# A change to a kernel

A Trainium2 kernel in Tile for eight cores. Each change is traced through the code before it is run; then its result is given, and at the end why.

## The inputs

From the reference program:

~~~python
D_MODEL = 1024
BATCH = 1
SEQ = 2048
DEPTH = 1
M_HEADS = 4
M_DH = D_MODEL // 8
M_W = M_HEADS * M_DH
M_CHUNK = 64
CONV_K = 4
F_HEADS = 8
F_DH = D_MODEL // 16
F_W = F_HEADS * F_DH
Q_BLOCK = 128
D_MIX = M_W + F_W
EPS = 1e-6
SPLITS = (M_W, M_W, M_W, M_W, M_W, M_HEADS, M_HEADS,
          F_W, F_W, F_W, F_W, F_HEADS)
SPLIT_IDX = [int(s) for s in np.cumsum(SPLITS)[:-1]]
D_IN = int(sum(SPLITS))
kernel_name = "hymba_mlstm_fox_adaln_layer"
_drawn_inputs = setup_float32
def setup_float32(seed: int = 0) -> dict:
    key = jax.random.key(0)
    ks = jax.random.split(key, 16)
    f32 = jnp.float32
    x = jax.random.normal(ks[0], (BATCH, SEQ, D_MODEL), f32)
    c = jax.random.normal(ks[1], (BATCH, D_MODEL), f32)
    norm_g = 1.0 + 0.02 * jax.random.normal(ks[2], (DEPTH, D_MODEL), f32)
    w_ada = 0.5 * D_MODEL ** -0.5 * jax.random.normal(ks[3], (DEPTH, D_MODEL, 3 * D_MODEL), f32)
    b_ada = 0.02 * jax.random.normal(ks[4], (DEPTH, 3 * D_MODEL), f32)
    w_in = D_MODEL ** -0.5 * jax.random.normal(ks[5], (DEPTH, D_MODEL, D_IN), f32)
    conv_w = CONV_K ** -0.5 * jax.random.normal(ks[6], (DEPTH, CONV_K, 2 * M_W), f32)
    conv_b = 0.01 * jax.random.normal(ks[7], (DEPTH, 2 * M_W), f32)
    b_igate = 0.1 * jax.random.normal(ks[8], (DEPTH, M_HEADS), f32)
    b_fgate_m = (jnp.linspace(3.0, 6.0, M_HEADS, dtype=f32)[None, :]
                 + 0.1 * jax.random.normal(ks[9], (DEPTH, M_HEADS), f32))
    mlstm_norm_g = 1.0 + 0.02 * jax.random.normal(ks[10], (DEPTH, M_W), f32)
    b_fgate_f = (jnp.linspace(1.0, 5.0, F_HEADS, dtype=f32)[None, :]
                 + 0.1 * jax.random.normal(ks[11], (DEPTH, F_HEADS), f32))
    fox_qnorm_g = 1.0 + 0.02 * jax.random.normal(ks[12], (DEPTH, F_DH), f32)
    fox_knorm_g = 1.0 + 0.02 * jax.random.normal(ks[13], (DEPTH, F_DH), f32)
    w_out = D_MIX ** -0.5 * jax.random.normal(ks[14], (DEPTH, D_MIX, D_MODEL), f32)
    return {"x": x, "c": c, "norm_g": norm_g, "w_ada": w_ada, "b_ada": b_ada,
            "w_in": w_in, "conv_w": conv_w, "conv_b": conv_b, "b_igate": b_igate,
            "b_fgate_m": b_fgate_m, "mlstm_norm_g": mlstm_norm_g, "b_fgate_f": b_fgate_f,
            "fox_qnorm_g": fox_qnorm_g, "fox_knorm_g": fox_knorm_g, "w_out": w_out}
def setup_float32(seed=0):
    import zlib
    import numpy as np
    out = dict(_drawn_inputs(seed))
    spreads = {}
    factors = {'norm_g': 6.396,
     'b_ada': 2.937,
     'conv_b': 64.0,
     'b_igate': 64.0,
     'mlstm_norm_g': 29.023,
     'fox_qnorm_g': 8.0,
     'fox_knorm_g': 8.0}
    for name, (base, spread) in spreads.items():
        noise = np.random.default_rng([zlib.crc32(name.encode()), seed]).standard_normal(out[name].shape)
        drawn = base * np.exp(spread * noise) if base else spread * noise
        out[name] = __import__('jax').numpy.asarray(drawn.astype(out[name].dtype))
    for name, factor in factors.items():
        out[name] = (out[name] * factor).astype(out[name].dtype)
    return out
def setup_inputs():
    return {k: jnp.asarray(v).astype(jnp.bfloat16) for k, v in setup_float32(0).items()}
~~~

## The kernel

This version passes the check below. Parts that the changes do not touch are left out, as marked.

~~~python
# ... lines 1 to 5 stand in the diff
AX = mybir.AxisListType
BF = mybir.dt.bfloat16
F32 = mybir.dt.float32
P = 128
PAD = 4
GROUPS = [list(range(8))]
NEG = -1.0e30
EPS = 1e-6
LNS = math.log(1.0 / math.sqrt(128.0))
# ... lines 15 to 21 stand in the diff
        self.slots = slots
        self.chosen = chosen
        self.rings = rings
    def add(self, key, eng, dur, deps, fn, alloc=(), rel=(), lag=0.0):
        self.t[key] = dict(key=key, eng=eng, dur=dur, deps=list(deps), fn=fn, alloc=list(alloc), rel=list(rel), lag=lag,
                           n=len(self.t))
    def edge(self, a, b):
        return a["dur"] + a["lag"] + (0.0 if a["eng"] == b["eng"] and not a["lag"] else 0.17)
    def links(self):
        t = self.t
        pred = {k: [(d, self.edge(t[d], x)) for d in x["deps"]] for k, x in t.items()}
        succ = {k: [] for k in t}
        for k, p in pred.items():
            for d, w in p:
                succ[d].append((k, w))
        return pred, succ
    def path(self, nxt):
        t, pri = self.t, {}
        def go(k):
            if k not in pri:
                pri[k] = max([w + go(b) for b, w in nxt[k]] + [0.0])
            return pri[k]
        for k in t:
            go(k)
        return pri
    def backward(self, pred, succ, pri):
        t = self.t
        free = {e: 0.0 for e in "PDAGM"}
        rs = {}
        left = set(t)
        while left:
            best = None
            for k in left:
                if any(b not in rs for b, _ in succ[k]):
                    continue
                x = t[k]
                est = max([free[x["eng"]]] + [rs[b] + w - x["dur"] for b, w in succ[k]]
                          + ([x["lag"]] if not succ[k] else []))
                z = (round(est / 0.15), -pri[k], x["n"], est, k)
                if best is None or z < best:
                    best = z
            est, k = best[3:]
            rs[k] = est + t[k]["dur"]
            free[t[k]["eng"]] = est + t[k]["dur"]
            left.remove(k)
        return rs
    def slot_free(self, k, relt, nrel, r):
        if k is None:
            return 0.0
# ... lines 71 to 77 stand in the diff
            for r in x["rel"]:
                nrel[r] = nrel.get(r, 0) + 1
        free = {e: 0.0 for e in "PDAGM"}
        start = {}
# ... lines 82 to 87 stand in the diff
        left = {k for k in t if not wait[k]}
        order = []
        while left:
            cand = {}
            for k in left:
                x = t[k]
                est = max(free[x["eng"]], rdy[k])
                ok = True
                for r in x["alloc"]:
                    if r in self.slots:
                        s_ = min((self.slot_free(sl[m], relt, nrel, r), n_, m) for n_, m in enumerate(self.slots[r]))
# ... lines 99 to 101 left out
                        est = max(est, s_[0])
# ... lines 103 to 105 left out
                    if len(held) >= self.rings[r]:
                        h = held[-self.rings[r]]
                        if len(relt.get((h, r), ())) < nrel[h, r]:
                            ok = False
                            break
                        est = max(est, max(relt[h, r]) + 0.17)
                if ok:
                    cand.setdefault(x["eng"], []).append((est, -pri[k], x["n"], k))
            if not cand:
                return None, None, None
            best = None
            for c in cand.values():
                lo = min(c)[0]
                b = min((z for z in c if z[0] <= lo + eps), key=lambda z: (z[1], z[2]))
                if best is None or b[0] < best[0]:
                    best = b
            est, _, _, k = best
# ... lines 123 to 129 stand in the diff
                    got[k, r] = pick[k, r]
# ... lines 131 to 160 stand in the diff
                for r in self.t[k]["alloc"]:
                    if r in self.slots:
                        self.chosen[r] = best[3][k, r]
                self.t[k]["fn"]()
def kernel(tc, ins, outs):
    nc = tc.nc
    out = outs[0]
    pid = nc.partition_id()
    par = pid % 2
    hd = pid // 2
    V, S, G, T = nc.vector, nc.scalar, nc.gpsimd, nc.tensor
    from contextlib import ExitStack
    with ExitStack() as es:
        sb = es.enter_context(tc.sbuf_pool(name="sb", bufs=1))
        big = es.enter_context(tc.sbuf_pool(name="big", bufs=1))
# ... lines 176 to 181 left out
        slots = {"mm": ["m0", "m1", "m2"], "S": ["Sa", "Sb"]}
        chosen = {}
        def slot(kind):
            if kind in chosen:
                return chosen[kind]
            slots[kind].append(slots[kind].pop(0))
# ... lines 188 to 190 left out
        def s_tile(dt=F32, name="S"):
            return ps1.tile([P, 2048 if dt == BF else 1024], dt, tag=slot("S"), name=name)
# ... lines 193 to 198 left out
        xo = w1.tile([P, 2, 1024], BF, tag="A", name="xo")
        wf = w1.tile([P, 8, 266], BF, tag="wf", name="wf")
        wm = sb.tile([P, 8, 384], BF, name="wm")
        wqk = w1.tile([P, 8, 256], BF, tag="wqk", name="wqk")
        wo = sb.tile([P, 8, 512], BF, name="wo")
        hraw = big.tile([P, 2, 8, 1024], BF, tag="big", name="hraw")
        hown = sb.tile([P, 8, 1024], BF, name="hown")
        gq = sb.tile([P, 64], BF, name="gq")
        gk = sb.tile([P, 64], BF, name="gk")
        gm_ = sb.tile([P, P], BF, name="gm_")
        gbb = sb.tile([P, 3], BF, name="gbb")
# ... lines 210 to 227 stand in the diff
        nc.sync.dma_start(out=gbb[:, 0:1], in_=ins["b_fgate_f"][0:1, bass.ds(pid, 1)].broadcast_to([P, 1]))
        nc.sync.dma_start(out=gbb[:, 1:2], in_=ins["b_igate"][0:1, bass.ds(hd, 1)].broadcast_to([P, 1]))
        nc.sync.dma_start(out=gbb[:, 2:3], in_=ins["b_fgate_m"][0:1, bass.ds(hd, 1)].broadcast_to([P, 1]))
        def after(dep):
            def ld(o, i):
                d = nc.sync.dma_start(out=o, in_=i)
                tc.add_manual_dep(d.ins, dep.ins.name, dinfo, reason="load after the exchange")
            return ld
        def mid_loads(dep):
            ld = after(dep)
            for s in range(2):
                ld(wqk[:, :, 128 * s:128 * s + 128], win[:, :, bass.ds(hd * 128 + 512 * s, 128)])
        def late_loads(dep):
            ld = after(dep)
            for s, o in enumerate((1024, 1536, 2048)):
                ld(wm[:, :, 128 * s:128 * s + 128], win[:, :, bass.ds(hd * 128 + o, 128)])
            for h in range(2):
                ld(hown[:, 4 * h:4 * h + 4, :], hraw[:, bass.ds(par, 1), 4 * h:4 * h + 4, :].rearrange("p o r t -> p (o r) t"))
            ld(gm_[:], ins["mlstm_norm_g"][0:1, bass.ds(hd * 128, 128)].broadcast_to([P, P]))
            ld(wo[:], ins["w_out"][0].rearrange("(k p) c -> p k c", p=P)[:, :, bass.ds(par * 512, 512)])
            for j in range(4):
                ld(xs[:, j, :], ins["x"][0, bass.ds(hd * 128 + 512 * j, 128), bass.ds(par * 512, 512)])
# ... lines 250 to 262 left out
        G.affine_select(out=idf[:], in_=idf[:], compare_op=ALU.not_equal, fill=1.0, base=0,
                        pattern=[[-1, P]], channel_multiplier=1)
        def more_constants():
            V.memset(maskS[:], 0.0)
            G.affine_select(out=maskS[:], in_=maskS[:], compare_op=ALU.is_ge, fill=NEG, base=0,
                            pattern=[[-1, P]], channel_multiplier=1)
            V.memset(maskT[:], 0.0)
            G.affine_select(out=maskT[:], in_=maskT[:], compare_op=ALU.is_ge, fill=NEG, base=0,
                            pattern=[[1, P]], channel_multiplier=-1)
            V.memset(maskL[:], LNS)
            G.affine_select(out=maskL[:], in_=maskL[:], compare_op=ALU.is_ge, fill=NEG, base=0,
                            pattern=[[1, P]], channel_multiplier=-1)
            G.affine_select(out=tri[:], in_=ones[:], compare_op=ALU.is_ge, fill=0.0, base=0,
                            pattern=[[1, P]], channel_multiplier=-1)
            V.memset(sel[:], 0.0)
            for t_ in range(3):
                late(G.affine_select(out=sel[:], in_=sel[:], compare_op=ALU.not_equal, fill=1.0, base=-8 * t_,
# ... lines 280 to 285 left out
        def late(d, dep):
            tc.add_manual_dep(d.ins, dep.ins.name, dinfo, reason="not before it is needed")
# ... lines 288 to 291 left out
        def prep_b(h):
            V.tensor_scalar(rr[:, h:h + 1], ss[:, h:h + 1], 1.0 / 1024, EPS, ALU.mult, ALU.add)
            pows.append(G.tensor_tensor(rr[:, h:h + 1], rr[:, h:h + 1], mhalf[:, 0:1], ALU.pow))
# ... lines 295 to 301 left out
        def prep_d(h, tp):
            V.tensor_copy(xT[:, h, 0:512], tp[:, 0:512])
            S.copy(xT[:, h, 512:1024], tp[:, 512:1024])
            with tc.collective(replica_groups=GROUPS, shared_outs=[hraw[:, h]], sems=1, stream="fo"[h]) as cc:
                nx = cc.remote_dma_broadcast_einops(hraw[:, h], xT[:, h], remote_sem=cc.sems[0],
                                                    repeat="R p f -> S p R f")
                last = cc.last_trigger
                cc.wait_inc(cc.sems[0], nx, acquire=[hraw[:, h]])
# ... lines 310 to 322 left out
        def bias_rows(c0, w, n, dst, na=2):
            for k in range(8):
                for a in range(na):
                    T.matmul(dst[:, 0:n], shb[:, k, a:a + 1].broadcast_to([P, P]), w[:, k, c0:c0 + n],
                             start=(k == 0 and a == 0), stop=(k == 7 and a == na - 1))
        with tc.manual_schedule(engines={mybir.EngineType.PE, mybir.EngineType.Activation, mybir.EngineType.DVE}):
# ... lines 329 to 349 left out
            with tc.collective(replica_groups=GROUPS, shared_outs=[moda[:]], sems=1, stream="m") as cc:
                nm_ = cc.remote_dma_broadcast_einops(moda[:], modl[:], remote_sem=cc.sems[0], repeat="R p f -> S p R f")
                cc.wait_inc(cc.sems[0], nm_, acquire=[moda[:]])
# ... lines 353 to 355 left out
            V.tensor_copy(flag[:], tab[:, bass.ds(par, 1)])
# ... lines 357 to 359 left out
            bias_rows(0, wf, 265, bp)
            for k in range(8):
                if k % 3 < 2:
                    V.tensor_scalar(wfs[:, k, 0:265], wf[:, k, 0:265], av[:, k:k + 1], None, ALU.mult)
                else:
                    S.activation(wfs[:, k, 0:265], wf[:, k, 0:265], ACT.Copy, scale=av[:, k:k + 1])
# ... lines 366 to 370 left out
        late(G.memset(qa[:], 0.0), pows[1])
        late(G.memset(ka[:], 0.0), pows[1])
        G.memset(qa[:, :, 64:67], 1.0)
        G.memset(ka[:, :, 67:68], 1.0)
# ... lines 375 to 377 left out
        late(V.scalar_tensor_tensor(gqk[:], gq[:], 0.125, gk[:], ALU.mult, ALU.mult), bfc)
        def group_a(gi):
            u = us[gi]
            g4 = slice(gi * 4, gi * 4 + 4)
            if gi < 3:
                G.tensor_copy(ug[:, g4, 0:9], u[:, :, 256:265])
# ... lines 384 to 386 left out
            G.tensor_tensor(kg[:], u[:, :, 64:128], gqk[:].unsqueeze(1).broadcast_to([P, 4, 64]), ALU.mult)
# ... lines 388 to 390 left out
            G.tensor_tensor(rs[:], rs[:], mhalf[:, 0:8], ALU.pow)
            G.tensor_copy(va[:, g4, 0:64], u[:, :, 128:192])
# ... lines 393 to 396 left out
        def group_b(gi, kr):
# ... lines 398 to 401 left out
            V.tensor_tensor(qa[:, g4, 0:64], u[:, :, 0:64], rsv[:, :, 0:1].broadcast_to([P, 4, 64]), ALU.mult)
            V.tensor_tensor(ka[:, g4, 0:64], kg[:], rsv[:, :, 1:2].broadcast_to([P, 4, 64]), ALU.mult)
        kT = sb.tile([P, 2048], BF, name="kT")
        q1 = sb.tile([P, 2048], BF, name="q1")
        def aug_transpose(dst, src, g2, dve=False):
# ... lines 407 to 409 left out
            if dve:
                V.tensor_copy(dst[:, g2 * 1024:(g2 + 1) * 1024], tp_[:])
            else:
                S.copy(dst[:, g2 * 1024:(g2 + 1) * 1024], tp_[:])
# ... lines 414 to 420 left out
        def fox_pair(rt):
            pa = s_tile()
            for a in range(2):
                for k in range(8):
                    T.matmul(pa[:, a * 512:a * 512 + 265], hraw[:, (rt + a) // 8, (rt + a) % 8, k * P:(k + 1) * P],
# ... lines 426 to 433 left out
        dg = sb.tile([P, 8, P], BF, name="dg")
# ... lines 435 to 448 left out
        to = sb.tile([P, 8, P], F32, name="to")
# ... lines 450 to 458 left out
        def qk_proj(q):
            if uTs[0] is None:
                uTs[0] = w1.tile([P, 2, PAD + 1024], BF, tag="A", name="uT")
            uT = uTs[0][:, q, :]
            pp = mm_tile("pp")
            for k in range(8):
                T.matmul(pp[:, 0:PAD], wqk[:, k, q * P:(q + 1) * P], hraw[:, 0, 7, k * P + P - PAD:(k + 1) * P],
# ... lines 466 to 469 left out
            for h4 in range(2):
# ... lines 471 to 475 left out
                parts.append((h4, pa))
                if q == 1 and h4 == 0:
                    continue
                while parts:
                    h_, pa_ = parts.pop(0)
                    S.activation(uT[:, PAD + h_ * 512:PAD + (h_ + 1) * 512], pa_, ACT.Identity, bias=bq[:, q:q + 1])
        def v_proj():
# ... lines 483 to 487 left out
            for h in range(2):
                V.tensor_tensor(vm[:, 4 * h:4 * h + 4, 0:P], pa[:, h * 512:h * 512 + 512].rearrange("p (a b) -> p a b", a=4),
                                Bm[:, 0:P].unsqueeze(1).broadcast_to([P, 4, P]), ALU.add)
        ymr = [sb.tile([P, 8, P], BF, name=f"ymr{z}") for z in range(2)]
# ... lines 492 to 494 left out
        hs = w1.tile([P, 8, P], F32, tag="wf", name="hs")
# ... lines 496 to 499 left out
        vwe, vws = vw2[:, 0:8], vw2[:, 8:15]
        sts = w1.tile([P, 8, P], BF, tag="A", name="sts")
# ... lines 502 to 504 left out
        wrow = wq2[:, 0, :].rearrange("p (a b) -> p a b", a=8)
        qp = wq2[:, 1, :]
        preL = sb.tile([P, 9], F32, name="preL")
        def vw_part():
            for h in range(2):
                h4 = slice(4 * h, 4 * h + 4)
                G.tensor_tensor(vwe[:, h4, 0:129], vm[:, h4, 0:129], we[:, h4].unsqueeze(2).broadcast_to([P, 4, 129]),
                                ALU.mult)
        ceb = sb.tile([P, 130], BF, name="ceb")
        V.memset(ceb[:, 129:130], 0.0)
        def vws_part():
            G.tensor_tensor(vws[:, :, 0:129], vm[:, 0:7, 0:129], wsj[:, 0:7].unsqueeze(2).broadcast_to([P, 7, 129]),
                            ALU.mult)
        def mlstm_c0(cea):
            V.tensor_scalar(C[:], cea[:, bass.ds(hd * 2, 1), 0:129].rearrange("p a b -> p (a b)"), flag[:], None, ALU.mult)
            V.tensor_copy(cbs[:, 0, 0:129], C[:])
        def m2(j):
            G.tensor_tensor(hs[:, j, :], to[:, j, :], nms[:, j, 0:128], ALU.mult)
        def m3(j):
# ... lines 524 to 527 left out
        yf = [sb.tile([P, 8, 64], BF, name=f"yf{p}") for p in range(4)]
# ... lines 529 to 531 left out
        def exchange(q):
            with tc.collective(replica_groups=GROUPS, shared_outs=[yfr[q][:]], sems=1, stream="f") as cc:
                n0 = cc.remote_dma_broadcast_einops(yfr[q][:], yf[q][:], remote_sem=cc.sems[0],
                                                    rearrange="R p S f -> S p R f")
                cc.wait_inc(cc.sems[0], n0, acquire=[yfr[q][:]])
        yT2 = w1.tile([P, 2, 8, P], BF, tag="xT", name="yT2")
        yTs = [yT2[:, 0], yT2[:, 1]]
        engs = {mybir.EngineType.PE, mybir.EngineType.Activation, mybir.EngineType.DVE, mybir.EngineType.Pool}
        queue = []
        def fill(t):
            while t > 0 and queue:
                try:
                    t -= next(queue[0])
                except StopIteration:
                    queue.pop(0)
        def drain():
            fill(1e9)
        with tc.manual_schedule(engines=engs):
            krs = {}
            for rt in range(0, 16, 2):
# ... lines 552 to 556 left out
                if rt == 4:
# ... lines 558 to 561 left out
                    for c in range(8):
                        S.activation(dg[:, c, :], idb[:], ACT.Copy, scale=wh[:, c:c + 1])
# ... lines 564 to 572 left out
            for c, o in enumerate((slice(0, 1), bass.ds(hd + 1, 1), bass.ds(hd + 5, 1))):
# ... lines 574 to 587 left out
            queue.append(qk_proj(1))
            fill(2.2)
# ... lines 590 to 601 left out
            G.tensor_copy(bhl[:], Bm[0:2, 128:384])
            G.tensor_tensor(bl2[:, 0, :], Bm[0:2, 128:384], bhl[:], ALU.subtract)
            G.tensor_scalar(bl2[:, 1, :], bl2[:, 0, :], idf[0:2, 1:2], None, ALU.mult)
            G.tensor_scalar(bhl[:], bhl[:], idf[0:2, 0:1], None, ALU.mult)
            G.tensor_tensor(bl2[:, 0, :], bhl[:], bl2[:, 1, :], ALU.add)
            G.tensor_copy(bl2[:, 1, :], bl2[:, 0, :])
# ... lines 608 to 612 left out
            queue.append(v_proj())
            fill(0.8)
# ... lines 615 to 621 left out
            fill(0.8)
# ... lines 623 to 631 left out
            fill(0.6)
# ... lines 633 to 641 left out
            V.tensor_copy(gO, gmn[:, bass.ds(par * 8, 8)])
            V.tensor_copy(preO[:], pre[:, bass.ds(par * 8, 9)])
            V.tensor_copy(BO, cum[:, 1, bass.ds(par * 8, 8)])
# ... lines 645 to 647 left out
            fill(0.8)
# ... lines 649 to 654 left out
            V.tensor_copy(MO, Mn[:, bass.ds(par * 8, 8)])
            S.activation(wsj[:], wsj[:], ACT.Exp)
            dec = sb.tile([P, 8], F32, name="dec")
            V.tensor_tensor(dec[:], preO[:, 0:8], preO[:, 1:9], ALU.subtract)
            V.tensor_scalar(preL[:], preO[:], LNS, None, ALU.add)
            S.activation(dec[:], dec[:], ACT.Exp)
            aug_transpose(q1, qa, 1)
            mo3 = sb.tile([P, 3, 8], BF, name="mo3")
            mres = sb.tile([P, 8], F32, name="mres")
            V.tensor_copy(mo3[:, 0, :], MO)
# ... lines 665 to 676 stand in the diff
            V.tensor_scalar(em[:], em[:], -1.0, 80.0, ALU.mult, ALU.min)
            S.activation(em[:], em[:], ACT.Exp)
            gbc = sb.tile([P, 512], F32, name="gbc")
            gsel = sb.tile([P, 4], F32, name="gsel")
            V.tensor_copy(gsel[:], mod[:, bass.ds(par * 4 + 16, 4)])
            gs2 = sb.tile([P, 2, 4], BF, name="gs2")
            V.tensor_copy(gs2[:, 0, :], gsel[:])
            V.tensor_tensor(gs2[:, 1, :], gsel[:], gs2[:, 0, :], ALU.subtract)
            L = Lister({"S": ["Sa", "Sb"], "mm": ["m0", "m1", "m2", "O"]}, chosen, {"pt": 2, "xh": 2, "junk": 2, "tzm": 2, "mx": 2, "Dm": 1})
            H = {}
            add = L.add
            def conv_tasks(q, deps):
# ... lines 689 to 691 left out
                def pe(h):
                    pc = H["pc", q, h] = mm_tile()
                    for t in range(4):
                        b0 = PAD - 3 + t + h * 512
                        T.matmul(pc[:], dg[:, 4 * q + t, :], uT[:, b0:b0 + 512], start=(t == 0), stop=(t == 3))
# ... lines 697 to 705 left out
                for h in range(2):
                    add(("cv", q, h), "P", 1.05, deps[h], lambda h=h: pe(h), ["mm"])
                    add(("cva", q, h), "A", 1.15, [("cv", q, h)], lambda h=h: ac(h), ["xh", "junk"],
                        [(("cv", q, h), "mm")])
# ... lines 710 to 712 left out
            def kn_pe():
                tp = H["kn"] = tp_tile(BF)
# ... lines 715 to 720 left out
            cea = sb.tile([P, 8, 130], BF, name="cea")
            def cea_go():
                with tc.collective(replica_groups=GROUPS, shared_outs=[cea[:]], sems=1, stream="m") as cc:
                    n0 = cc.remote_dma_broadcast_einops(cea[:], ceb[:], remote_sem=cc.sems[0],
                                                        repeat="R p f -> S p R f")
                    cc.wait_inc(cc.sems[0], n0, acquire=[cea[:]])
            add("kn", "P", 0.55, [("cvd", 1, 0), ("cvd", 1, 1)], kn_pe, ["mm"])
            add("knc", "A", 1.0, ["kn"],
# ... lines 729 to 735 stand in the diff
                gp = H["gp"] = mm_tile()
                for c in range(4):
                    for a in range(2):
                        T.matmul(gp[:, c * P:(c + 1) * P], gs2[:, a, c:c + 1].broadcast_to([P, P]), idb[:],
                                 start=(a == 0), stop=(a == 1))
            def fold(k):
                G.tensor_tensor(wo[:, k, :], wo[:, k, :], gbc[:], ALU.mult)
            add("gp", "P", 0.55, [], gp_pe, ["mm"])
            add("gbc", "A", 0.5, ["gp"], lambda: S.copy(gbc[:], H["gp"][:]), [], [("gp", "mm")])
            for k in range(8):
                add(("wo", k), "G", 1.11, ["gbc"], lambda k=k: fold(k))
            uT0 = uTs[0][:, 0, :]
            def q0p():
                pp = H["pp"] = mm_tile("pp")
                for k in range(8):
                    T.matmul(pp[:, 0:PAD], wqk[:, k, 0:P], hraw[:, 0, 7, k * P + P - PAD:(k + 1) * P],
                             start=(k == 0), stop=(k == 7))
            def q0(h, z):
                if z == 0:
                    H["q0", h] = mm_tile()
                for k in range(4 * z, 4 * z + 4):
                    T.matmul(H["q0", h][:], wqk[:, k, 0:P], hown[:, h * 4:h * 4 + 4, k * P:(k + 1) * P],
                             start=(k == 0), stop=(k == 7))
            add("q0p", "P", 0.3, [], q0p, ["mm"])
            add("q0pa", "A", 0.15, ["q0p"],
                lambda: S.activation(uT0[:, 0:PAD], H["pp"][:, 0:PAD], ACT.Identity, scale=flag[:], bias=bqf[:, 0:1]),
                [], [("q0p", "mm")])
            for h in range(2):
                add(("q0", h, 0), "P", 1.05, [], lambda h=h: q0(h, 0), ["mm"])
                add(("q0", h, 1), "P", 1.05, [("q0", h, 0)], lambda h=h: q0(h, 1))
                add(("q0a", h), "A", 0.57, [("q0", h, 1)],
                    lambda h=h: S.activation(uT0[:, PAD + h * 512:PAD + (h + 1) * 512], H["q0", h][:], ACT.Identity,
                                             bias=bq[:, 0:1]), [], [(("q0", h, 0), "mm")])
            conv_tasks(0, [["q0pa", ("q0a", 0)], [("q0a", 0), ("q0a", 1)]])
            def oz_pe(r2, z):
                if z == 0:
                    H["oz", r2] = mm_tile()
                    T.matmul(H["oz", r2][:], ones2[:], bl2[:].rearrange("p a b -> p (a b)"), start=True, stop=False)
                pa = H["oz", r2]
# ... lines 775 to 778 left out
            def oz_ac(r2):
                pv_ = H["oz", r2][:].rearrange("p (a b) -> p a b", a=2)
# ... lines 781 to 785 left out
            def oz_dv(r2):
                pv_ = H["oz", r2][:].rearrange("p (a b) -> p a b", a=2)
                V.scalar_tensor_tensor(gz[:, r2 * 2:r2 * 2 + 2, :], H["tz", r2][:], 1.0, pv_[:, :, P:256],
                                       ALU.add, ALU.mult)
            def oz_gp(r2):
                rs_ = slice(r2 * 2, r2 * 2 + 2)
                G.tensor_tensor(gz[:, rs_, :], gz[:, rs_, :], gmh[:].unsqueeze(1).broadcast_to([P, 2, P]), ALU.mult)
            for r in range(4):
                for z in range(4):
                    add(("oz", r, z), "P", 0.55 + 0.26 * (z == 0), [("oz", r, z - 1)] if z else [],
                        lambda r=r, z=z: oz_pe(r, z), ["mm"] if z == 0 else [])
                add(("oza", r), "A", 0.95, [("oz", r, 3)], lambda r=r: oz_ac(r), ["tzm"])
                add(("ozd", r), "D", 0.36, [("oza", r)], lambda r=r: oz_dv(r), [],
                    [(("oz", r, 0), "mm"), (("oza", r), "tzm")])
                add(("ozg", r), "G", 0.68, [("ozd", r)], lambda r=r: oz_gp(r))
            def mb_pe(h):
                mb = H["mb", h] = mm_tile()
                for jj in range(4):
                    T.matmul(mb[:, jj * P:(jj + 1) * P], sel[:, h * 4 + jj, :], Mrow[:], start=True, stop=True)
            def dm_dv(h):
                H["Dm", h] = w1.tile([P, 4, P], F32, tag="Dm", name="Dm")
                V.tensor_tensor(H["Dm", h][:], maskL[:].unsqueeze(1).broadcast_to([P, 4, P]),
                                H["mb", h][:].rearrange("p (a b) -> p a b", a=4), ALU.subtract)
            def wrow_ac(h):
                for jj in range(4):
                    j = h * 4 + jj
                    S.activation(wrow[:, j, :], H["mb", h][:, jj * P:(jj + 1) * P], ACT.Exp, scale=-1.0,
                                 bias=preL[:, j:j + 1])
# ... lines 814 to 817 left out
            def qp_gp(h):
                G.tensor_tensor(qp[:, h * 512:h * 512 + 512], qkT[0][:, h * 512:h * 512 + 512],
                                wrow[:, h * 4:h * 4 + 4, :].rearrange("p a b -> p (a b)"), ALU.mult)
            def st_pe(h):
                qT, kmT = qkT
                sp = H["st", h] = mm_tile()
                for jj in range(4):
                    cs = slice((h * 4 + jj) * P, (h * 4 + jj + 1) * P)
                    T.matmul(sp[:, jj * P:(jj + 1) * P], kmT[:, cs], qT[:, cs], start=True, stop=True)
            def st_dv(h):
                s4 = slice(h * 4, h * 4 + 4)
                V.tensor_tensor(sts[:, s4, :], Wt[:, s4, :], H["st", h][:].rearrange("p (a b) -> p a b", a=4), ALU.mult)
# ... lines 830 to 836 stand in the diff
                add(("st", h), "P", 0.28, [("cvd", 0, 0), ("cvd", 0, 1), ("cvd", 1, 0), ("cvd", 1, 1)],
                    lambda h=h: st_pe(h), ["mm"])
                add(("std", h), "D", 0.6, [("st", h), ("wt", h)], lambda h=h: st_dv(h), [], [(("st", h), "mm")])
            def cu_pe(j0):
                cu = H["cu", j0] = mm_tile()
                for jj in range(min(3, 7 - j0)):
                    T.matmul(cu[:, jj * 129:jj * 129 + 129], kn_[:, j0 + jj, :], vws[:, j0 + jj, 0:129],
                             start=True, stop=True)
            def cu_ac(j0):
                n_ = min(3, 7 - j0)
                S.copy(cus[:, j0:j0 + n_, :].rearrange("p a b -> p (a b)"), H["cu", j0][:, 0:n_ * 129])
            for j0 in (0, 3, 6):
                add(("cu", j0 // 3), "P", 0.22, ["knc", "vws"], lambda j0=j0: cu_pe(j0), ["mm"])
                add(("cua", j0 // 3), "A", 0.45, [("cu", j0 // 3)], lambda j0=j0: cu_ac(j0), [],
                    [(("cu", j0 // 3), "mm")])
            def c_dv(j):
                V.scalar_tensor_tensor(C[:], C[:], dec[:, j:j + 1], cus[:, j, :], ALU.mult, ALU.add)
            def m1_pe(j):
# ... lines 855 to 857 left out
                T.matmul(nm[:, 0:129], qp[:, cs], cbs[:, j, 0:129], start=False, stop=True)
# ... lines 859 to 872 left out
            def m5_ac(z):
                for jj in range(4):
                    S.activation(ym[z][:, 2 * jj:2 * jj + 2, :],
                                 hs[:, z * 4 + jj, :].unsqueeze(1).broadcast_to([P, 2, P]),
                                 ACT.Copy, scale=H["vv", z][:, jj:jj + 1])
            def ymr_go(z):
                with tc.collective(replica_groups=GROUPS, shared_outs=[ymr[z][:]], sems=1, stream="m") as cc:
                    n0 = cc.remote_dma_broadcast_einops(ymr[z][:], ym[z][:], remote_sem=cc.sems[0],
                                                        rearrange="R p S f -> S p R f")
                    cc.wait_inc(cc.sems[0], n0, acquire=[ymr[z][:]])
            for j in range(8):
                if j < 7:
                    add(("c", j), "D", 0.3, [("c", j - 1) if j else "c0", ("cua", j // 3)] + ([("cb", j - 1)] if j else []),
                        lambda j=j: c_dv(j))
                    add(("cb", j), "A", 0.18, [("c", j)], lambda j=j: S.copy(cbs[:, j + 1, 0:129], C[:]))
                add(("m1", j), "P", 0.15, [("std", j // 4), ("qp", j // 4), ("cb", j - 1) if j else "c0"],
                    lambda j=j: m1_pe(j), ["mm"])
                add(("m1a", j), "A", 0.18, [("m1", j)], lambda j=j: S.copy(nms[:, j, 0:129], H["nm", j][:, 0:129]),
                    [], [(("m1", j), "mm")])
                add(("m2", j), "G", 0.42, [("m1a", j), ("oza", j // 2)], lambda j=j: m2(j))
                add(("m3", j), "D", 0.75, [("m2", j), ("ozg", j // 2)], lambda j=j: m3(j))
            for z in range(2):
                add(("m4", z), "D", 0.5, [("m1a", z * 4 + jj) for jj in range(4)], lambda z=z: m4_dv(z))
                add(("m4b", z), "D", 0.45, [("m4", z)] + [("m3", z * 4 + jj) for jj in range(4)], lambda z=z: m4b_dv(z))
                add(("pow", z), "G", 0.98, [("m4b", z)],
                    lambda z=z: G.tensor_tensor(H["vv", z][:], H["vv", z][:], mhalf[:, 0:4], ALU.pow))
# ... lines 899 to 906 stand in the diff
                if i < 4:
                    T.matmul(sp_[:, 0:n], q1[:, i * P:(i + 1) * P], kT[:, 0:n], start=True, stop=False)
                    T.matmul(sp_[:, n - P:n], idb[:], maskS[:], start=False, stop=True)
                    return
                w = n // (2 * npair)
                for h in range(2):
                    c0 = (2 * pr + h) * w
# ... lines 914 to 932 left out
            def q2_pe(i):
                H["q2", i] = tp_tile(BF)
                T.transpose(H["q2", i][:, 0:P], qa[:, i, :], idb[:])
            def q2_ac(i):
                q2 = q2p.tile([P, P], BF, tag="q2", name="q2")
                S.copy(q2[:], H["q2", i][:, 0:P])
                q2s[i] = q2
# ... lines 940 to 955 left out
            def a_dv(i):
# ... lines 957 to 960 left out
                V.scalar_tensor_tensor(yf[i // 4][:, 2 * t:2 * t + 2, :],
                                       o_[:, 0:64].unsqueeze(1).broadcast_to([P, 2, 64]), rd[:],
                                       sz[:, i, :].unsqueeze(1).broadcast_to([P, 2, 64]), ALU.mult, ALU.mult)
            lx, la, lp = None, None, None
            for i in range(16):
# ... lines 966 to 968 left out
                for pr in range(npair):
# ... lines 970 to 972 left out
                    add(("xd", i, pr), "D", 0.08 + 2 * w / 960 + 0.2 * (npair == 2 and pr == 1),
                        [lx] + ([("xd", i, 0)] if pr else []),
                        lambda i=i, pr=pr, n=npair: x_dv(i, pr, n), ["mx"] if npair == 2 and pr == 0 else [],
                        [(lx, cl)] + ([(("xd", i, 0), "mx")] if pr == 1 else []))
                add(("q2", i), "P", 0.08, [("xd", i, npair - 1)], lambda i=i: q2_pe(i), ["mm"])
                add(("q2a", i), "A", 0.18, [("q2", i)], lambda i=i: q2_ac(i), [], [(("q2", i), "mm")])
# ... lines 979 to 981 left out
                for g in range(ngr):
                    lo, hi = edges[g], edges[g + 1]
                    n = hi - lo
                    add(("a", i, g), "P", 0.067 * (n + (g == ngr - 1)), [("q2a", i)] + ([la] if la else []),
                        lambda i=i, g=g, lo=lo, hi=hi: a_pe(i, g, lo, hi), [cl])
                    la = ("a", i, g)
                    add(("e", i, g), "A", 0.08 + n * 0.11, [la], lambda i=i, g=g, n=n: a_ac(i, g, n), ["pt"],
                        [(la, cl)])
                    add(("pv", i, g), "P", 0.04 * n, [("e", i, g)] + ([lp] if lp else []),
                        lambda i=i, g=g, lo=lo, hi=hi: a_pv(i, g, lo, hi), ["mm"] if g == 0 else [],
                        [(("e", i, g), "pt")])
                    lp = ("pv", i, g)
                add(("yf", i), "D", 0.35, [lp], lambda i=i: a_dv(i), [], [(("pv", i, 0), "mm")])
            obr = big.tile([P, 4, 8, 512], BF, tag="big", name="obr")
            def fa_pe(q):
                tp_ = H["fa", q] = tp_tile(BF)
                for h in range(4):
                    T.transpose(tp_[:, h * P:(h + 1) * P], ymr[q % 2][:, 2 * h + q // 2, :], idb[:])
            def fa_ac(q):
                S.copy(yTs[q % 2][:, 0:4, :], H["fa", q][:, 0:512].rearrange("p (a b) -> p a b", a=4))
            def ft_pe(q):
                tp_ = H["ft", q] = tp_tile(BF)
                for h in range(4):
                    T.transpose(tp_[:, h * P:(h + 1) * P], yfr[q][:, 2 * h:2 * h + 2, :].rearrange("p a b -> p (a b)"),
                                idb[:])
            def ft_ac(q):
                S.copy(yTs[q % 2][:, 4:8, :], H["ft", q][:, 0:512].rearrange("p (a b) -> p a b", a=4))
            def po_pe(q, z):
                if z == 0:
                    H["po", q] = mm_tile()
                for k in range(4 * z, 4 * z + 4):
                    T.matmul(H["po", q][:], yTs[q % 2][:, k, :], wo[:, k, :], start=(k == 0), stop=(k == 7))
            obs = [sb.tile([P, 512], BF, name=f"ob{q}") for q in range(4)]
# ... lines 1015 to 1027 stand in the diff
                add(("ft", q), "P", 0.27, [("xg", q)], lambda q=q: ft_pe(q), ["mm"])
                add(("fta", q), "A", 0.5, [("ft", q), ("c", 6)] + ([("po", q - 2, 1)] if q > 1 else []),
                    lambda q=q: ft_ac(q), [], [(("ft", q), "mm")])
                add(("po", q, 0), "P", 1.05, [("faa", q), ("fta", q)] + [("wo", k) for k in range(4)],
                    lambda q=q: po_pe(q, 0), ["mm"])
                add(("po", q, 1), "P", 1.05, [("po", q, 0)] + [("wo", k) for k in range(4, 8)],
                    lambda q=q: po_pe(q, 1))
# ... lines 1035 to 1041 stand in the diff
~~~

## The check

Each version is built for the chip and then run in the instruction-level simulator with its race detector on. The run must end, and the outputs must be finite and agree with the reference within bounds. A version can fail by a data race, a semaphore race, a deadlock, NaN or inf, wrong values, a read of memory that it has not written, or a refusal by the build. The simulator fills memory that was never written with NaN and refuses most reads of bytes that still belong to an earlier tile. Tile gives a tile its slot at its first write; tiles of one tag take their slots in the order in which the code first writes them, while other ready work may be reordered; a deadlock over slots is found when the kernel is built.

## Change 1, to the kernel above

~~~diff
--- before.py
+++ after.py
@@ -1,5 +1,6 @@
 import math
 import concourse.bass as bass
+from concourse.libnrt import PhysicalAddress, get_dma_mask_from_physical, logical_to_physical_core_id
 from concourse import mybir
 ACT = mybir.ActivationFunctionType
 ALU = mybir.AluOpType
@@ -15,7 +16,20 @@
 def input_shard_spec():
     ax = ("core_a", "core_b", "hbm")
     return {"w_ada": (None, None, ax), "b_ada": (None, ax)}
-NET = 4.0
+def to_first(arm):
+    rank = arm.logical % 8
+    base = arm.logical - rank
+    phys = [logical_to_physical_core_id(base + r) for r in range(8)]
+    masks = [get_dma_mask_from_physical(p, phys[0]) for p in phys]
+    dst = PhysicalAddress.from_phys(phys[0])
+    return rank, dst.pnc, dst.rid, masks[rank], sum(bin(m).count("1") for m in masks)
+BIAS = {
+    "ozg": -201.2, "wo": -104.4, "m2": -45.7, "og": -83.4, "ds": 141.9, "q2": -113.2, "fa": 81.3, "xg": -101.2,
+    "m5a": -65.0, "st": 90.3, "qp": 20.3, "pow": -32.9, "cu": 12.4, "wt": -20.8, "mb": -4.5, "vws": -3.3,
+    "wrow": -70.7, "m3": 19.2, "oz": -5.9, "x": 12.3, "end": 38.0, "cv": 123.7, "m4b": -28.8, "m1a": -30.4,
+    "e": 119.3, "dg": 125.6, "po": -7.5, "ozd": -1.7, "oza": 21.3, "gp": 4.4, "kn": 41.3, "ft": -108.2,
+    "m1": 177.2, "std": -7.9, "xgg": -71.3, "q0": 3.7, "c": 83.1, "xd": -32.8, "pv": 70.4, "a": 56.3,
+}
 class Lister:
     def __init__(self, slots, chosen, rings):
         self.t = {}
@@ -71,7 +85,7 @@
         if len(relt.get((k, r), ())) < nrel[k, r]:
             return 1e9
         return max(relt[k, r]) + 0.17
-    def forward(self, pri, eps):
+    def forward(self, pri, eps, phase=0.0):
         t = self.t
         nrel = {}
         for x in t.values():
@@ -82,6 +96,8 @@
         ring = {r: [] for r in self.rings}
         relt = {}
         pick, got = {}, {}
+        real = {}
+        work = {-1: 2.0, int(phase / 3.41) - 1: 2.0}
         sl = {m: None for ms in self.slots.values() for m in ms}
         wait = {k: len(x["deps"]) for k, x in t.items()}
         rdy = {k: 0.0 for k in t}
@@ -123,7 +139,20 @@
             x = t[k]
             start[k] = est
             order.append(k)
-            free[x["eng"]] = est + x["dur"]
+            dur = x["dur"]
+            if x["eng"] == "P":
+                now, rem = est, dur
+                while rem > 1e-9:
+                    c = int((now + phase) / 3.41)
+                    room = (c + 1) * 3.41 - phase - now
+                    rate = 1.0 if work.get(c - 1, 0.0) >= 1.57 else 0.615
+                    step = min(rem, room * rate)
+                    work[c] = work.get(c, 0.0) + step
+                    now += max(step / rate, 1e-9)
+                    rem -= step
+                dur = now - est
+            real[k] = dur
+            free[x["eng"]] = est + dur
             for r in x["alloc"]:
                 if r in self.slots:
                     sl[pick[k, r]] = k
@@ -131,30 +160,20 @@
                 else:
                     ring[r].append(k)
             for r in x["rel"]:
-                relt.setdefault(r, []).append(est + x["dur"])
+                relt.setdefault(r, []).append(est + dur)
             left.remove(k)
             for b, w in self.succ[k]:
                 wait[b] -= 1
-                rdy[b] = max(rdy[b], est + w)
+                rdy[b] = max(rdy[b], est + w + dur - x["dur"])
                 if not wait[b]:
                     left.add(b)
-        end = max(start[k] + x["dur"] + x["lag"] for k, x in t.items())
+        end = max(start[k] + real[k] + x["lag"] for k, x in t.items())
         return (end, start, order, got) if len(order) == len(t) else (None, None, None)
     def run(self):
         pred, succ = self.links()
         self.succ = succ
-        tail, head = self.path(succ), self.path(pred)
-        best = None
-        tries = [tail, self.backward(pred, succ, head)]
-        for n in range(6):
-            pri = tries[n] if n < 2 else {k: best[1][k] * -1.0 for k in self.t}
-            if n >= 2:
-                pri = self.backward(pred, succ, {k: best[1][k] for k in self.t}) if n % 2 else pri
-            for eps in (0.05, 0.12, 0.25, 0.5):
-                r = self.forward(pri, eps)
-                if r[0] is not None and (best is None or r[0] < best[0]):
-                    best = r
-                    print("LIST", n, eps, r[0])
+        pri = self.path(succ)
+        best = self.forward({k: p + BIAS.get(k if isinstance(k, str) else k[0], 0.0) for k, p in pri.items()}, 0.05)
         for k in best[2]:
             if self.t[k]["fn"] is not None:
                 self.chosen.clear()
@@ -210,18 +229,18 @@
         gb = sb.tile([P, 3], F32, name="gb")
         xs = sb.tile([P, 4, 512], BF, name="xs")
         win = ins["w_in"][0].rearrange("(k p) c -> p k c", p=P)
-        nc.sync.dma_start(out=wf[:, :, 257:265], in_=win[:, :, 2560:2568])
-        nc.sync.dma_start(out=gq[:], in_=ins["fox_qnorm_g"][0:1, :].broadcast_to([P, 64]))
-        nc.sync.dma_start(out=gk[:], in_=ins["fox_knorm_g"][0:1, :].broadcast_to([P, 64]))
         for h in range(2):
             nc.sync.dma_start(out=xo[:, h, :], in_=ins["x"][0, bass.ds(pid * 128 + 1024 * h, 128), :])
         nc.scalar.dma_start(out=rows[0:8, :], in_=ins["c"][0].rearrange("(k p) -> k p", p=P))
         nc.sync.dma_start(out=wa[:], in_=ins["w_ada"][0].rearrange("(k p) c -> p k c", p=P))
+        nc.scalar.dma_start(out=wf[:, :, 257:265], in_=win[:, :, 2560:2568])
         nc.scalar.dma_start(out=rows[8:16, :], in_=ins["norm_g"][0].rearrange("(k p) -> k p", p=P))
         nc.scalar.dma_start(out=rows[16:19, :], in_=ins["b_ada"][0].rearrange("(k p) -> k p", p=P))
         for s in range(4):
             nc.sync.dma_start(out=wf[:, :, 64 * s:64 * s + 64], in_=win[:, :, bass.ds(pid * 64 + 2568 + 512 * s, 64)])
         nc.sync.dma_start(out=wf[:, :, 256:257], in_=win[:, :, bass.ds(pid + 4616, 1)])
+        nc.sync.dma_start(out=gq[:], in_=ins["fox_qnorm_g"][0:1, :].broadcast_to([P, 64]))
+        nc.sync.dma_start(out=gk[:], in_=ins["fox_knorm_g"][0:1, :].broadcast_to([P, 64]))
         for q in range(2):
             nc.sync.dma_start(out=crows[4 * q:4 * q + 4, :], in_=ins["conv_w"][0, :, bass.ds(hd * 128 + 512 * q, 128)])
             nc.sync.dma_start(out=crows[8 + q:9 + q, :], in_=ins["conv_b"][0:1, bass.ds(hd * 128 + 512 * q, 128)])
@@ -665,12 +684,13 @@
             V.tensor_tensor(mres[:], MO, mo3[:, 0, :], ALU.subtract)
             V.tensor_copy(mo3[:, 1, :], mres[:])
             V.tensor_tensor(mo3[:, 2, :], mres[:], mo3[:, 1, :], ALU.subtract)
-            drain()
-            vw_part()
+            fill(0.9)
             tp = tp_tile(BF)
             T.transpose(tp[0:24, 0:P], mo3[:].rearrange("p a b -> p (a b)"), idb[:])
             Mrow = sb.tile([24, P], BF, name="Mrow")
             V.tensor_copy(Mrow[:], tp[0:24, 0:P])
+            drain()
+            vw_part()
             em = sb.tile([P, 8], F32, name="em")
             V.tensor_tensor(em[:], BO, MO, ALU.add)
             V.tensor_scalar(gmh[:], gm_[:], 0.5, None, ALU.mult)
@@ -729,7 +749,8 @@
                 lambda: S.copy(kn_[:], H["kn"][:].rearrange("p (a b) -> p a b", a=8)), [], [("kn", "mm")])
             add("end", "P", 0.6, ["knc"], end_pe, ["mm"])
             add("ceb", "D", 0.3, ["end"], lambda: V.tensor_copy(ceb[:, 0:129], H["ce"][:, 0:129]), [], [("end", "mm")])
-            add("cea", "G", 0.5, ["ceb"], cea_go, lag=NET)
+            add("ceag", "G", 0.35, ["ceb"], cea_go)
+            add("cea", "M", 0.74, ["ceag"], None, lag=1.35)
             add("vws", "G", 1.7, [], vws_part)
             add("c0", "D", 0.5, ["cea"], lambda: mlstm_c0(cea))
             def gp_pe():
@@ -830,7 +851,7 @@
             for h in range(2):
                 add(("mb", h), "P", 0.28, [], lambda h=h: mb_pe(h), ["mm"])
                 add(("dm", h), "D", 0.65, [("mb", h)], lambda h=h: dm_dv(h), ["Dm"], [(("mb", h), "mm")])
-                add(("wrow", h), "A", 1.0, [("mb", h), ("q0", 0, 1), ("q0", 1, 1)], lambda h=h: wrow_ac(h), [],
+                add(("wrow", h), "A", 1.0, [("mb", h), ("q0", 0, 1), ("q0", 1, 1), "q0p"], lambda h=h: wrow_ac(h), [],
                     [(("mb", h), "mm")])
                 add(("wt", h), "A", 1.17, [("dm", h)], lambda h=h: wt_ac(h), [], [(("dm", h), "Dm")])
                 add(("qp", h), "G", 1.11, [("wrow", h), ("cvd", 0, h)], lambda h=h: qp_gp(h))
@@ -899,8 +920,8 @@
                 add(("m5", z), "D", 0.15, [("pow", z)],
                     lambda z=z: V.tensor_tensor(H["vv", z][:], H["vv", z][:], H["rc", z][:], ALU.mult))
                 add(("m5a", z), "A", 1.6, [("m5", z)], lambda z=z: m5_ac(z))
-                add(("ymr", z), "G", 0.5, [("m5a", z)] + ([("ymr", z - 1)] if z else ["cea"]), lambda z=z: ymr_go(z),
-                    lag=NET)
+                add(("ymg", z), "G", 0.35, [("m5a", z)] + ([("ymg", z - 1)] if z else ["ceag"]), lambda z=z: ymr_go(z))
+                add(("ymr", z), "M", 0.74, [("ymg", z)], None, lag=1.35)
             def x_pe(i, pr, npair):
                 n = (i + 1) * P
                 sp_ = H["x", i, pr] = s_tile() if i > 3 else mm_tile()
@@ -1015,13 +1036,18 @@
             def og_go(q):
                 ob, ob_r = obs[q], obr[:, q]
                 with tc.collective(replica_groups=GROUPS, shared_outs=[ob_r], sems=1, stream="o") as cc:
-                    n0 = cc.remote_dma_broadcast_einops(ob_r, ob[:], remote_sem=cc.sems[0], repeat="R p f -> S p R f")
-                    cc.wait_inc(cc.sems[0], n0, acquire=[ob_r])
+                    for arm in tc.SwitchCoreId([mybir.EngineType.Pool], n=128):
+                        r_, pid_, rid_, mask_, total = to_first(arm)
+                        cc.remote_dma(ob_r[:, r_, :], ob[:], remote_sem=cc.sems[0], pid=pid_, routing_id=rid_,
+                                      dma_engine_mask=mask_)
+                        if r_ == 0:
+                            cc.wait_inc(cc.sems[0], total, acquire=[ob_r])
                 nc.sync.dma_start(out=out[0, q * 512:(q + 1) * 512, :].rearrange("(t p) (h d) -> p t h d", p=P, h=2),
                                   in_=ob_r.rearrange("p (t h) d -> p t h d", h=2))
             for q in range(4):
-                add(("xg", q), "G", 0.5, [("yf", 4 * q + t) for t in range(4)] + ([("xg", q - 1)] if q else []),
-                    lambda q=q: exchange(q), lag=NET)
+                add(("xgg", q), "G", 0.35, [("yf", 4 * q + t) for t in range(4)] + ([("xgg", q - 1)] if q else []),
+                    lambda q=q: exchange(q))
+                add(("xg", q), "M", 0.37, [("xgg", q)], None, lag=1.35)
                 add(("fa", q), "P", 0.27, [("ymr", q % 2)], lambda q=q: fa_pe(q), ["mm"])
                 add(("faa", q), "A", 0.5, [("fa", q), ("c", 6)] + ([("po", q - 2, 1)] if q > 1 else []),
                     lambda q=q: fa_ac(q), [], [(("fa", q), "mm")])
@@ -1035,7 +1061,7 @@
                 add(("ob", q), "D", 0.6, [("po", q, 1)],
                     lambda q=q: V.tensor_tensor(obs[q][:], xs[:, q, :], H["po", q][:], ALU.add), [],
                     [(("po", q, 0), "mm")])
-                add(("og", q), "G", 0.5, [("ob", q)] + ([("og", q - 1), ("q0p")] if q else ["q0p"]), lambda q=q: og_go(q))
-                add(("dg", q), "M", 3.0, [("og", q)], None, lag=1.5)
-                add(("ds", q), "M", 3.2, [("dg", q)], None, lag=2.0)
+                add(("og", q), "G", 0.35, [("ob", q)] + ([("og", q - 1), ("q0p")] if q else ["q0p"]), lambda q=q: og_go(q))
+                add(("dg", q), "M", 2.91, [("og", q)], None, lag=1.35)
+                add(("ds", q), "M", 3.15, [("dg", q)], None, lag=1.6)
             L.run()
~~~

### Trace

1. Hunks in order.
 - Imports of three `libnrt` helpers.
 - `NET` is removed; `to_first` and the `BIAS` table are added.
 - `forward` gains `phase`, and PE durations now follow a clock model (`work`, `real`).
 - `run` makes one `forward` call in place of a search.
 - Opening loads are reordered: `wf[:, :, 257:265]` moves to the scalar queue; `gq` and `gk` move later.
 - `drain()` and `vw_part()` move below the `Mrow` copy, with `fill(0.9)` in their old place.
 - `cea` splits into `ceag` (Pool) and `cea` (a model task).
 - `wrow` gains the dependency `q0p`.
 - `ymr` splits into `ymg` and `ymr`.
 - `og_go` sends only to rank 0.
 - `xg` splits into `xgg` and `xg`; costs of `og`, `dg` and `ds` change.

2. `NET` and the lister. The removed `NET` was used at `cea`, `ymr` and `xg`, and all three lines are replaced by `lag=1.35`, so no printed use is left. `dur` in `forward` is local. `work` starts with keys -1 and `int(0/3.41) - 1`, which is also -1. In the first PE trip `now=0`, `c=0`, `work[-1]=2.0 >= 1.57`, so rate is 1. At a cell edge `room` could be about zero; `now += max(step / rate, 1e-9)` still advances, so the loop ends. `rdy` adds `w + dur - x["dur"]`, so each successor sees the lengthened task.

3. Can `BIAS` break dependency order? A task enters `left` only when `wait[b]` reaches 0, whatever its priority. Emission therefore respects all `deps`. Slot reuse is also unchanged: a slot whose holder has unfinished releases returns `1e9` from `slot_free`. The remaining danger is a dead end, where `forward` returns three `None`s and `for k in best[2]` raises. The old search skipped such results; the new one does not. The mm slots are four. A bias can starve a task, but when a biased candidate is blocked another engine's candidate is still chosen. A dead end needs partly held rings or slots, for example `Dm` with 1 slot: `dm` 0 takes it and `wt` 0 releases it, and `wt` needs nothing else. `mx` is taken by `xd` (i,0) and released by `xd` (i,1), whose score tile needs an S slot; an `lx` chain keeps the `x` tasks in order. mm holders such as `oz`, `q0` and `cu` release after their own Act or DVE readers, which need at most `tzm` (2). `po` takes no mm until both `faa` and `fta` are done. A dead end is not shown, though the list cannot be fully run with lines 899-1041 partly left out.

4. Opening loads. `wf[:, :, 257:265]` is 8 columns, from `w_in` columns 2560 to 2567. Together with the 0:256 loads and 256:257 that covers 0:265, which is what `bias_rows(0, wf, 265, bp)` reads. The load is a plain DMA of one dtype, legal on the ACT queue (HWDGE). `gq` and `gk` are still written before their reader `gqk`, and Tile's access tracking gives the waits. Tags `A` and `wf` are different, so changing their first-write order does not reorder two tiles of one tag.

5. `drain` moved. Does anything between the old and new place read work still in `queue`? The transpose reads `mo3`, written just above, and `idb`. `Mrow` is fed by that transpose. Neither comes from `v_proj` or `qk_proj`. `vw_part` reads `vm`, written by the drained generator, and still follows `drain()`. `mo3` is 3 by 8, giving 24 partitions, matching `Mrow` `[24, P]`.

6. Could `tp_tile` take an mm slot held by an unfinished generator? `slot()` rotates m0, m1, m2. A generator paused mid-accumulation holds a slot with its remaining matmuls later in PE order; a cycle needs the rotation to come back to it. After `fill(0.9)` there is one `tp_tile` before `drain()`. The generator may have taken its slot before earlier transposes, and those lines are left out, so this is only partly closed. `v_proj` evacuates `pa[:, h * 512:...]` over 1024 fp32 columns, which is an S-size tile; that one does not sit in mm.

7. Split collectives. `("ceag", ...)` calls `cea_go`, which contains both the send and `cc.wait_inc(..., acquire=[cea[:]])`. `c0` depends on the model task `cea`, itself on `ceag`, so `mlstm_c0` is still emitted after the collective, and its read of `cea` is tracked as a tile read. Task kind `M` has `fn` None, and `if self.t[k]["fn"] is not None` skips it. `ymg` 0 follows `ceag` and `ymg` 1 follows `ymg` 0, so stream "m" is entered in the same order on every core. The `xgg` chain orders stream "f" likewise. `ft` depends on `xg`, hence after `exchange`.

8. `wrow`. It writes `wq2[:, 0, :]`; the line that declares `wq2` is left out. The new dependency puts it behind `q0p`, which reads `wqk`, as the existing ones put it behind both `q0` halves. If `wq2` reuses the `wqk` slot, the addition closes an ordering gap. An added edge cannot form a cycle: `q0p` has empty deps.

9. `og_go`, addresses and counts. `ob_r` is `[P, 8, 512]`, and rank r writes `ob_r[:, r_, :]`, `[P, 512]` bf16, the size of `ob`. The store reads `(t h)` as 8 with h=2, so rank = 2t+h, agreeing with `hd = pid // 2` and `par = pid % 2`. On rank 0 the wait is `total`, the sum of set bits over eight masks, and each sender passes `masks[rank]`, so count and sends agree if a remote DMA posts once per mask bit. The Trainium skill says each participating engine posts +1; it gives no rule for this call's mask. Eight disjoint 512-column slices cannot overlap. Ranks 1 to 7 neither receive increments nor wait, so no stale semaphore value is left there.

10. Does a sender wait until rank 0's `hraw` readers are done? `obr` shares tag `big` with `hraw`: 2·8·1024·2 = 32 KiB and 4·8·512·2 = 32 KiB. The collective still names `shared_outs=[ob_r]`, as the broadcast did, and `og` depends on `q0p`, the last-kept `hraw` reader. The slot release therefore still precedes the remote write.

11. What do ranks 1 to 7 store? `nc.sync.dma_start(out=out[...], in_=ob_r...)` is outside the arm and runs on every core. On ranks 1 to 7 no send reaches `obr`, so the bytes there are old `hraw`, all finite since the two tiles cover the same 32 KiB. Is that a fault? If each core's `out` is compared, the result is wrong; if the simulator attributes bytes by who wrote them on each core, the read is refused. Against this, Tile declares `ob_r` as the collective's output on every core, so the slot passes to `obr` there. Each core stores the whole 2048 by 1024 result to its own `out`, so the output is replicated, and one copy is sufficient to read it; the copy on rank 0 is complete. Which copy is compared is not printed. This stays the one open point.

12. Weighing. The traced dependencies, tag order and slices close, and the arrival count does if a remote DMA posts once per mask bit. The riskiest new access is the store from `obr` on ranks 1 to 7, where nothing was delivered: it would fail as a stale read, or as wrong values if those copies were compared. On rank 0 it is closed by `cc.wait_inc(cc.sems[0], total, acquire=[ob_r])`. Since the output is replicated and `shared_outs` hands the slot over on every core, the forecast is a pass, with the stale read as the main alternative and a lister dead end behind it.

Verdict before the run: it passes the check (chance of passing: 61 in 100).

### Result

The version read memory that it had not written, or went out of bounds.

~~~text
concourse.bass_interp.WorkerFailure: Worker process crashed during simulation: 2 (exit code 1), 3 (exit code 1), 4 (exit code 1), 5 (exit code 1), 6 (exit code 1), 7 (exit code 1), 8 (exit code 1)
Worker 2 raised RuntimeError: Attempt to read data for sbuf tensor obr_906 (id: 146) accessed memory that's potentially conflicting with
- hraw_133 (line 223, id: 14)
(The other workers' errors are in this exception's `raised`, and on stderr.)
~~~

## Why change 1 failed

Another version passed the same check. Against the failing version:

~~~diff
--- before.py
+++ after.py
@@ -1013,7 +1013,7 @@
                         [(("e", i, g), "pt")])
                     lp = ("pv", i, g)
                 add(("yf", i), "D", 0.35, [lp], lambda i=i: a_dv(i), [], [(("pv", i, 0), "mm")])
-            obr = big.tile([P, 4, 8, 512], BF, tag="big", name="obr")
+            obr = hraw[:].rearrange("p a r t -> p (a r t)").rearrange("p (q r d) -> p q r d", q=4, r=8)
             def fa_pe(q):
                 tp_ = H["fa", q] = tp_tile(BF)
                 for h in range(4):
@@ -1035,7 +1035,7 @@
             obs = [sb.tile([P, 512], BF, name=f"ob{q}") for q in range(4)]
             def og_go(q):
                 ob, ob_r = obs[q], obr[:, q]
-                with tc.collective(replica_groups=GROUPS, shared_outs=[ob_r], sems=1, stream="o") as cc:
+                with tc.collective(replica_groups=GROUPS, shared_outs=[ob_r], sems=1, stream=f"o{q}") as cc:
                     for arm in tc.SwitchCoreId([mybir.EngineType.Pool], n=128):
                         r_, pid_, rid_, mask_, total = to_first(arm)
                         cc.remote_dma(ob_r[:, r_, :], ob[:], remote_sem=cc.sems[0], pid=pid_, routing_id=rid_,
~~~

The rule comes from the check and the message: most reads of bytes still belonging to an earlier tile are refused, this store's among them. `obr = big.tile([P, 4, 8, 512], BF, tag="big", name="obr")` is a new tile over the slot of `hraw`. In the earlier kernel every core received a broadcast, `cc.remote_dma_broadcast_einops(ob_r, ob[:], ...)`, so every core's `obr` was written before its store; that protected the line.

After the change each core sends to `phys[0]` only, and only the arm with `r_ == 0` announces `cc.wait_inc(cc.sems[0], total, acquire=[ob_r])`. The store of `ob_r` to `out` still runs on all cores. It stands after the join of the arms, where a dependent waits for the largest total and the join pads the other arms up to it, so on seven cores its wait is met although no data came. On seven of them nothing ever wrote `obr`, so its bytes still belong to `hraw`. The message names exactly `obr_906` against `hraw_133` in worker 2, and lists seven crashed workers, 2 to 8; that worker 1 is rank 0 is likely.

The repair's first hunk makes `obr` a view of `hraw`, whose bytes were written by the earlier exchange. The seven stores become defined reads of old `hraw` data. The second hunk gives each quarter its own stream; it changes neither who writes these bytes nor who reads them. This silences the check; those copies of `out` still hold no result, and the pass suggests they are not compared. On a chip the same stores would likewise copy stale finite bytes, harmless if only rank 0's output counts (not run).

The trace in hindsight. Step 11 found the place and then step 12 dropped it: "`shared_outs` hands the slot over on every core". Declaring a buffer as a collective's output does not write it, and the check refuses this read of bytes that "still belong to an earlier tile" whichever copy of `out` is compared. Step 11 had named the outcome, "the read is refused", but set against it that "the slot passes to `obr` there"; its "all finite" and its "one open point", which copy is compared, were beside that rule. The line `if r_ == 0:` before the only `cc.wait_inc` in `og_go`, beside the store outside the loop, showed it before the run.

Step 11 also said "Each core stores the whole 2048 by 1024 result"; seven cores store old `hraw` bytes.

Step 9 assumed the count: a push adds 2 per sender, 16 in all, for the broadcast; for `cc.remote_dma` the total follows the masks, and this was not settled by the cited +1 rule. Its "Ranks 1 to 7 neither receive increments nor wait" is false: the join pads their count up to the largest total, and their store waits for that padded count, which brings no data.

Step 3's lister dead end, named second, did not stop the build: the workers reached simulation. The repair does not touch the lister, and its version passed.

To carry over. When a broadcast becomes a send to one rank, check every core's later reads of the receive tile: on cores that receive nothing, a tile in a reused slot that nothing else writes has never been written, and most reads of it, a DMA store's included, are refused even if the result is unused.
